# A change to a kernel

A Trainium2 kernel in Tile for eight cores. Each change is traced through the code before it is run; then its result is given, and at the end why.

## The inputs

From the reference program:

~~~python
D_MODEL = 1024
BATCH = 1
SEQ = 2048
DEPTH = 1
N_HEADS = 16
HEAD_DIM = D_MODEL // N_HEADS
N_MIXERS = 2
CHUNK = 64
LEFT_CHUNKS = 8
BAND = (LEFT_CHUNKS + 1) * CHUNK
REL_CLIP = 128
N_REL = (CHUNK - 1) + REL_CLIP + 1
Q_BLOCK = 128
D_FF = int(math.ceil(D_MODEL * 8 / 3 / 256) * 256)
N_A_LAYERS = (DEPTH + N_MIXERS - 1) // N_MIXERS
RMS_EPS = 1e-6
kernel_name = "hybrid_chunkattn_stickbreak_trunk"
_drawn_inputs = setup_float32
def setup_float32(seed: int = 0) -> dict:
    key = jax.random.key(0)
    ks = jax.random.split(key, 12)
    d, f = D_MODEL, D_FF
    nrm = lambda k, shape, fan: jax.random.normal(k, shape, jnp.float32) * (fan ** -0.5)
    gain = lambda k: 1.0 + 0.02 * jax.random.normal(k, (DEPTH, d), jnp.float32)
    return {
        "x": jax.random.normal(ks[0], (BATCH, SEQ, d), jnp.float32),
        "g_pre_mix": gain(ks[1]),
        "g_post_mix": gain(ks[2]),
        "w_qkv": nrm(ks[3], (DEPTH, d, 3 * d), d),
        "w_o": nrm(ks[4], (DEPTH, d, d), d),
        "rel_bias": 0.5 * jax.random.normal(ks[5], (N_A_LAYERS, N_HEADS, N_REL), jnp.float32),
        "g_pre_ffn": gain(ks[6]),
        "g_post_ffn": gain(ks[7]),
        "w_gate": nrm(ks[8], (DEPTH, d, f), d),
        "w_up": nrm(ks[9], (DEPTH, d, f), d),
        "w_down": nrm(ks[10], (DEPTH, f, d), f),
    }
def setup_float32(seed=0):
    import zlib
    import numpy as np
    out = dict(_drawn_inputs(seed))
    spreads = {}
    factors = {'g_post_mix': 3.414, 'g_pre_ffn': 3.305, 'g_post_ffn': 4.957}
    for name, (base, spread) in spreads.items():
        noise = np.random.default_rng([zlib.crc32(name.encode()), seed]).standard_normal(out[name].shape)
        drawn = base * np.exp(spread * noise) if base else spread * noise
        out[name] = __import__('jax').numpy.asarray(drawn.astype(out[name].dtype))
    for name, factor in factors.items():
        out[name] = (out[name] * factor).astype(out[name].dtype)
    return out
def setup_inputs():
    return {k: jnp.asarray(v).astype(jnp.bfloat16) for k, v in setup_float32(0).items()}
~~~

## The kernel

This version passes the check below.

~~~python
import numpy as np
import concourse.bass as bass
import concourse.tile as tile
from concourse import mybir
from concourse.libnrt import (
    PhysicalAddress,
    get_dma_mask_from_physical,
    logical_to_physical_core_id,
)
BF = mybir.dt.bfloat16
F32 = mybir.dt.float32
ACT = mybir.ActivationFunctionType
ALU = mybir.AluOpType
EPS = 1e-6
H = 16
FF = 2816
NF = 22
def input_shard_spec():
    return {"x": (None, ("core_a", "core_b", "hbm"), None)}
def _peer(arm, r):
    lg = arm.logical - arm.logical % 8 + r
    me = logical_to_physical_core_id(arm.logical, arm.node_id_4, trn_type="TRN2")
    phys = logical_to_physical_core_id(lg, arm.node_id_4, trn_type="TRN2")
    pa = PhysicalAddress.from_phys(phys)
    return dict(
        pid=pa.pnc,
        routing_id=pa.rid,
        dma_engine_mask=get_dma_mask_from_physical(me, phys),
    )
def _inc(arm, src):
    lg = arm.logical - arm.logical % 8 + src
    me = logical_to_physical_core_id(arm.logical, arm.node_id_4, trn_type="TRN2")
    phys = logical_to_physical_core_id(lg, arm.node_id_4, trn_type="TRN2")
    return bin(get_dma_mask_from_physical(phys, me)).count("1")
def kernel(tc, ins, outs):
    nc = tc.nc
    out = outs[0]
    x_d, wqkv_d, wo_d = ins["x"], ins["w_qkv"], ins["w_o"]
    GROUPS = [list(range(8))]
    POOL, SP = mybir.EngineType.Pool, mybir.EngineType.SP
    from contextlib import ExitStack
    es = ExitStack()
    with es:
        sb = es.enter_context(tc.sbuf_pool(name="sb", bufs=1))
        dr = es.enter_context(
            tc.tile_pool(name="dr", bufs=1, space=bass.MemoryType.DRAM)
        )
        ps = es.enter_context(tc.psum_pool(name="ps", bufs=1))
        def T(name, shape, dtype, offset):
            return sb.tile(shape, dtype, name=name, offset=offset)
        WK, WV, WQ, WO, GA, UP, REST = 0, 16384, 32768, 49152, 65536, 110592, 155648
        cur = [REST]
        def R(name, shape, dtype):
            n = int(np.prod(shape[1:])) * (4 if dtype == F32 else 2)
            o = cur[0]
            cur[0] += (n + 31) // 32 * 32
            t = T(name, shape, dtype, o)
            return t
        wk = T("wk", [128, 8, 1024], BF, WK)
        wv = T("wv", [128, 8, 1024], BF, WV)
        wq = T("wq", [128, 8, 1024], BF, WQ)
        wo = T("wo", [128, 8, 1024], BF, WO)
        x_sb = R("x_sb", [128, 2, 1024], BF)
        act0_off = cur[0]
        cur[0] += 5632
        hT = T("hT", [128, 8, 256], BF, act0_off)
        x2 = [x_sb[:, i, :] for i in range(2)]
        gpm = R("gpm", [128, 1024], BF)
        qbd_off = cur[0]
        qbd = R("qbd", [128, 2, 8, 2, 128], BF)
        kt_own = R("kt_own", [128, 8, 256], BF)
        kt_halo = R("kt_halo", [128, 2, 8, 256], BF)
        v_own = R("v_own", [128, 2, H, 65], BF)
        v_halo = R("v_halo", [128, 2, 2, H, 65], BF)
        eb_off = cur[0]
        eb = R("eb", [128, H, 2, 128], BF)
        ident = R("ident", [128, 128], BF)
        anti = R("anti", [128, 128], BF)
        gT = R("gT", [128, 16], F32)
        stat = R("stat", [128, 64], F32)
        mhalf = R("mhalf", [128, 1], F32)
        assert cur[0] <= 212800, cur[0]
        def after(inst, *others):
            for o in others:
                tc.add_manual_dep(
                    inst.ins, o.ins.name,
                    mybir.DependencyInfo(mybir.DependencyClass.Sync, mybir.DependencyReason.DATA),
                    reason="bound the loads in flight",
                )
        stream = []
        def load(dst, src, ahead=2, behind=None):
            d = nc.sync.dma_start(out=dst, in_=src)
            if behind is None and len(stream) >= ahead:
                behind = stream[-ahead]
            if behind is not None:
                after(d, behind)
            stream.append(d)
            return d
        rb = T("rb", [H, 192], BF, GA)
        ext = T("ext", [H, 384], BF, GA + 512)
        nb = T("nb", [H, 1], F32, GA + 2048)
        graw = T("graw", [16, 128], BF, GA + 4096)
        x_v = x_d[0].rearrange("(t p) c -> p t c", p=128)
        wqkv_v = wqkv_d[0].rearrange("(k p) c -> p k c", p=128)
        nc.sync.dma_start(out=x_sb[:, 0, :], in_=x_v[:, 0, :])
        nc.scalar.dma_start(out=x_sb[:, 1, :], in_=x_v[:, 1, :])
        nc.sync.dma_start(
            out=graw[0:8, :], in_=ins["g_pre_mix"][0].rearrange("(a b) -> a b", b=128)
        )
        nc.scalar.dma_start(
            out=graw[8:16, :], in_=ins["g_pre_ffn"][0].rearrange("(a b) -> a b", b=128)
        )
        for k0 in range(0, 8, 2):
            load(wk[:, k0 : k0 + 2, :], wqkv_v[:, k0 : k0 + 2, 1024:2048], 99)
        nc.gpsimd.dma_start(out=rb[:], in_=ins["rel_bias"][0])
        warm = T("warm", [128, 128], BF, UP + 4096)
        nc.vector.memset(warm[:], 0.0)
        nc.vector.memset(mhalf[:], -0.5)
        nc.gpsimd.memset(ext[:], 1.0)
        wps = ps.tile([128, 128], F32, name="wps", tag="acc", bufs=3)
        for _ in range(48):
            nc.tensor.matmul(wps[:], lhsT=warm[:], rhs=warm[:], start=True, stop=True)
        nc.gpsimd.memset(anti[:], 0.0)
        nc.gpsimd.affine_select(
            out=anti[:], in_=anti[:], compare_op=ALU.not_equal, fill=1.0, base=-127,
            pattern=[[1, 128]], channel_multiplier=1,
        )
        nc.gpsimd.memset(ident[:], 0.0)
        nc.gpsimd.affine_select(
            out=ident[:], in_=ident[:], compare_op=ALU.not_equal, fill=1.0, base=0,
            pattern=[[-1, 128]], channel_multiplier=1,
        )
        nstat = [0]
        def st_col():
            c = nstat[0]
            nstat[0] += 1
            return stat[:, c : c + 1]
        def rstd_of(last, first=None):
            r, e = st_col(), st_col()
            if first is None:
                nc.gpsimd.tensor_scalar(e, last, EPS, None, ALU.add)
            else:
                f = st_col()
                nc.gpsimd.tensor_scalar(f, first, EPS, None, ALU.add)
                nc.gpsimd.tensor_tensor(e, last, f, ALU.add)
            nc.gpsimd.tensor_tensor(r, e, mhalf[:], ALU.pow)
            return r
        sq = [T(f"sq{t}", [128, 1024], BF, UP + 2048 * t) for t in range(2)]
        dg = [T(f"dg{t}", [128, 128], F32, UP + 4608 + 512 * t) for t in range(2)]
        ones = T("ones", [128, 128], F32, UP + 5632)
        nc.vector.memset(ones[:], 1.0)
        rs = []
        for t in range(2):
            ms = st_col()
            if t == 0:
                nc.scalar.activation(sq[t][:], x_sb[:, t, :], ACT.Square, scale=1.0 / 32, accum_out=ms)
            else:
                nc.vector.scalar_tensor_tensor(
                    sq[t][:], x_sb[:, t, :], 1.0 / 1024, x_sb[:, t, :], ALU.mult, ALU.mult, accum_out=ms
                )
            rs.append(rstd_of(ms))
        nc.vector.tensor_scalar(nb[:], rb[:, 191:192], -1.0, None, ALU.mult)
        nc.scalar.activation(ext[:, 64:256], rb[:], ACT.Exp, bias=nb[:], scale=1.0)
        nc.gpsimd.tensor_copy(ext[:, 0:64], ext[:, 64:65].to_broadcast([H, 64]))
        ext_d = dr.tile([H, 384], BF, name="ext_d")
        nc.gpsimd.dma_start(out=ext_d[:], in_=ext[:])
        gps = ps.tile([128, 512], F32, name="gps", tag="o", bufs=2)
        nc.tensor.matmul(gps[:, 0:16], lhsT=graw[:], rhs=ident[0:16, 0:16], start=True, stop=True)
        nc.vector.tensor_copy(gT[:], gps[:, 0:16])
        for t in range(2):
            for k0 in (0, 4):
                tp = ps.tile([128, 4, 128], F32, name="tp", tag="st", bufs=3)
                for k in range(4):
                    nc.tensor.matmul(
                        tp[:, k, :], lhsT=x_sb[:, t, (k0 + k) * 128 : (k0 + k + 1) * 128],
                        rhs=anti[:], start=True, stop=True,
                    )
                if k0:
                    for k in range(4):
                        nc.scalar.activation(
                            hT[:, 4 + k, t * 128 : (t + 1) * 128], tp[:, k], ACT.Copy,
                            scale=gT[:, 4 + k : 5 + k],
                        )
                else:
                    nc.vector.tensor_tensor(
                        hT[:, k0 : k0 + 4, t * 128 : (t + 1) * 128], tp[:],
                        gT[:, k0 : k0 + 4].unsqueeze(2).to_broadcast([128, 4, 128]), ALU.mult,
                    )
        rps = ps.tile([128, 512], F32, name="rps", tag="o", bufs=2)
        rcol = R("rcol", [128, 2], F32)
        rbc = R("rbc", [128, 256], F32)
        for t in range(2):
            nc.vector.tensor_scalar(dg[t][:], anti[:], rs[t], None, ALU.mult)
            nc.tensor.matmul(rps[:, t * 128 : (t + 1) * 128], lhsT=ones[:], rhs=dg[t][:], start=True, stop=True)
            nc.tensor.matmul(rps[:, 256 + t : 257 + t], lhsT=dg[t][:], rhs=ones[:, 0:1], start=True, stop=True)
        nc.vector.tensor_copy(rbc[:], rps[:, 0:256])
        nc.vector.tensor_copy(rcol[:], rps[:, 256:258])
        for k0 in (0, 4):
            load(wv[:, k0 : k0 + 4, :], wqkv_v[:, k0 : k0 + 4, 2048:3072], behind=stream[1])
        exd = ext_d[:]
        for h0 in (0, 8):
            load(
                eb[:, h0 : h0 + 8],
                bass.AP(exd.tensor, exd.offset + 384 * h0, [[1, 128], [384, 8], [1, 256]]),
                99,
            )
        load(wq[:, :, 0:512], wqkv_v[:, :, 0:512], 99)
        load(wq[:, :, 512:1024], wqkv_v[:, :, 512:1024], 2)
        nc.gpsimd.memset(v_halo[:], 0.0)
        nc.vector.memset(kt_halo[:], 0.0)
        nc.gpsimd.memset(v_own[:, :, :, 64:65], 1.0)
        nc.gpsimd.memset(qbd[:], 0.0)
        wg = T("wg", [128, 8, FF], BF, GA)
        wu = T("wu", [128, 8, FF], BF, UP)
        wo_v = wo_d[0].rearrange("(k p) c -> p k c", p=128)
        for k0 in (0, 4):
            load(wo[:, k0 : k0 + 4], wo_v[:, k0 : k0 + 4], 1 if k0 == 0 else 2)
        load(gpm[:], ins["g_post_mix"][0].partition_broadcast(128))
        g_v = ins["w_gate"][0].rearrange("(k p) c -> p k c", p=128)
        u_v = ins["w_up"][0].rearrange("(k p) c -> p k c", p=128)
        for c0 in range(0, FF, 352):
            load(wg[:, :, c0 : c0 + 352], g_v[:, :, c0 : c0 + 352])
            load(wu[:, :, c0 : c0 + 352], u_v[:, :, c0 : c0 + 352])
        kacc = [
            ps.tile([128, 2, 256], F32, name="kacc", tag="acc" if j < 3 else "st", bufs=3) for j in range(4)
        ]
        for k0 in range(0, 8, 2):
            for dt in range(8):
                for k in range(k0, k0 + 2):
                    nc.tensor.matmul(
                        kacc[dt // 2][:, dt % 2, :], lhsT=wk[:, k, dt * 128 : (dt + 1) * 128],
                        rhs=hT[:, k, :], start=(k == 0 and dt % 2 == 0), stop=(k == 7), skip_group_check=True,
                    )
        for j in range(4):
            nc.vector.tensor_tensor(
                kt_own[:, 2 * j : 2 * j + 2, :], kacc[j][:], rbc[:].unsqueeze(1).to_broadcast([128, 2, 256]), ALU.mult
            )
        vacc = {}
        for i, (t, n) in enumerate(((0, 0), (0, 1), (1, 0), (1, 1))):
            vacc[t, n] = ps.tile([128, 512], F32, name="va", tag="st" if i < 2 else "acc", bufs=3)
        for k0 in (0, 4):
            for t, n in ((0, 0), (0, 1), (1, 0), (1, 1)):
                for k in range(k0, k0 + 4):
                    nc.tensor.matmul(
                        vacc[t, n][:], lhsT=hT[:, k, t * 128 : (t + 1) * 128],
                        rhs=wv[:, k, n * 512 : (n + 1) * 512], start=(k == 0), stop=(k == 7),
                    )
        for t, n in ((0, 0), (0, 1), (1, 0), (1, 1)):
            nc.scalar.activation(
                v_own[:, t, n * 8 : (n + 1) * 8, 0:64], vacc[t, n][:].rearrange("p (h d) -> p h d", d=64),
                ACT.Copy, scale=rcol[:, t : t + 1],
            )
        pieces = []
        for a in (0, 4):
            pieces.append((kt_own[:, a : a + 4, :], kt_halo, lambda d, a=a: kt_halo[:, d, a : a + 4, :]))
        for t in range(2):
            pieces.append((v_own[:, t], v_halo, lambda d, t=t: v_halo[:, d, t]))
        with tc.collective(
            replica_groups=GROUPS, shared_outs=[kt_halo[:], v_halo[:]], sems=4, alternate_barrier_sems=True
        ) as cc:
            for arm in tc.SwitchCoreId([POOL], n=256):
                rank = arm.logical % 8
                if rank == 7:
                    cc.wait_entry_barrier(synchronizes=[kt_halo[:], v_halo[:]])
                for i, (own, _, slot) in enumerate(pieces):
                    for d in (1, 2):
                        if rank + d < 8:
                            cc.remote_dma(
                                slot(2 - d), own, remote_sem=cc.sems[i], **_peer(arm, rank + d),
                            )
                for i, (_, _, slot) in enumerate(pieces):
                    inc = sum(_inc(arm, rank - d) for d in (1, 2) if rank - d >= 0)
                    if inc:
                        cc.wait_inc(
                            cc.sems[i], inc, acquire=[slot(0), slot(1)], expected_ns=(5000, 5000, 7000, 7000)[i]
                        )
        PB = [T(f"P{j}", [128, 5, 2, 128], BF, WV + 2560 * j if j < 6 else WK + 2560 * (j - 6)) for j in range(10)]
        On = T("On", [128, 1024], BF, WK + 10240)
        OT = T("OT", [128, 8, 128], BF, WK + 12288)
        mg = T("mg", [128, 1024], BF, WK + 14336)
        linv = [R(f"linv{i}", [128, H], F32) for i in range(2)]
        th = [R(f"th{j}", [128, 2, 128], F32) for j in range(2)]
        assert cur[0] <= 212880, cur[0]
        print("rest", cur[0])
        def q_proj(m):
            qa = ps.tile([128, 512], F32, name="qa", tag="acc", bufs=3)
            for k in range(8):
                nc.tensor.matmul(
                    qa[:, 0:256], lhsT=wq[:, k, m * 128 : (m + 1) * 128], rhs=hT[:, k, :],
                    start=(k == 0), stop=(k == 7),
                )
            qv = qa[:, 0:256].rearrange("p (t q) -> p t q", q=128)[:, :, ::-1]
            rv = rbc[:].rearrange("p (t q) -> p t q", q=128)[:, :, ::-1]
            for a in range(2):
                sl = slice(64 * a, 64 * a + 64)
                nc.vector.scalar_tensor_tensor(qbd[sl, :, m, a, :], qv[sl], 0.125, rv[sl], ALU.mult, ALU.mult)
        def kt_tile(i, m):
            if i < 4:
                return kt_halo[:, i // 2, m, (i % 2) * 128 : (i % 2 + 1) * 128]
            return kt_own[:, m, (i - 4) * 128 : (i - 3) * 128]
        def v_tile(i, h):
            if i < 4:
                return v_halo[:, i // 2, i % 2, h, :]
            return v_own[:, i - 4, h, :]
        npb = [0]
        pbuf = {}
        def scores(qt, m):
            P = pbuf[qt, m] = PB[npb[0] % 10]
            npb[0] += 1
            for lo, n in ((3, 2), (1, 2), (0, 1)):
                s = ps.tile([128, 2, 2, 128], F32, name="s", tag="st", bufs=3)
                for j in range(n):
                    nc.tensor.matmul(
                        s[:, j], lhsT=kt_tile(qt + lo + j, m), rhs=qbd[:, qt, m], start=True, stop=True,
                    )
                nc.scalar.activation(P[:, lo : lo + n], s[:, 0:n], ACT.Exp)
            ebv = eb[:, 2 * m : 2 * m + 2, ::-1, :].rearrange("p h t q -> p t h q")
            nc.vector.tensor_tensor(P[:, 3:5], P[:, 3:5], ebv, ALU.mult)
            nc.gpsimd.memset(P[64:128, 0, :, 64:128], 0.0)
        ops = {}
        def pv(qt, m):
            P = pbuf[qt, m]
            if m % 2 == 0:
                ops[qt] = ps.tile([128, 4, 65], F32, name="o", tag="o", bufs=2)
            o = ops[qt]
            for a in range(2):
                for i, t in enumerate((3, 4, 1, 2, 0)):
                    nc.tensor.matmul(
                        o[:, 2 * (m % 2) + a, :], lhsT=P[:, t, a, :], rhs=v_tile(qt + t, 2 * m + a),
                        start=(i == 0), stop=(i == 4),
                    )
            if m % 2:
                g = m // 2
                lv = linv[qt][:, 4 * g : 4 * g + 4]
                nc.vector.reciprocal(lv, o[:, :, 64:65].rearrange("p h o -> p (h o)"))
                nc.vector.tensor_tensor(
                    On[:, g * 256 : (g + 1) * 256].rearrange("p (h d) -> p h d", d=64),
                    o[:, :, 0:64], lv.unsqueeze(2).to_broadcast([128, 4, 64]), ALU.mult,
                )
        def out_proj(qt):
            for half in range(2):
                tp = ps.tile([128, 4, 128], BF, name="tpo", tag="acc", bufs=3)
                for k in range(4):
                    nc.tensor.transpose(tp[:, k, :], On[:, (4 * half + k) * 128 : (4 * half + k + 1) * 128], ident[:])
                nc.vector.tensor_copy(OT[:, 4 * half : 4 * half + 4], tp[:])
            parts = []
            for n in range(2):
                ma = ps.tile([128, 512], F32, name="ma", tag="acc", bufs=3)
                for k in range(8):
                    nc.tensor.matmul(
                        ma[:], lhsT=OT[:, k, :], rhs=wo[:, k, n * 512 : (n + 1) * 512],
                        start=(k == 0), stop=(k == 7),
                    )
                c = st_col()
                sl = slice(n * 512, (n + 1) * 512)
                nc.scalar.activation(h2[:, sl], ma[:], ACT.Square, scale=1.0 / 32, accum_out=c)
                nc.vector.tensor_tensor(mg[:, sl], ma[:], gpm[:, sl], ALU.mult)
                parts.append(c)
            r = rstd_of(parts[1], parts[0])
            nc.vector.scalar_tensor_tensor(x2[qt], mg[:], r, x_sb[:, qt, :], ALU.mult, ALU.add)
            c = st_col()
            nc.scalar.activation(h2[:], x2[qt], ACT.Square, scale=1.0 / 32, accum_out=c)
            r2 = rstd_of(c)
            nc.vector.tensor_scalar(h2[:], x2[qt], r2, None, ALU.mult)
        def ffn_in(qt):
            for half in range(2):
                tp2 = ps.tile([128, 4, 128], BF, name="tp2", tag="acc", bufs=3)
                for k in range(4):
                    nc.tensor.transpose(tp2[:, k, :], h2[:, (4 * half + k) * 128 : (4 * half + k + 1) * 128], ident[:])
                nc.vector.tensor_tensor(
                    h2T[qt][:, 4 * half : 4 * half + 4], tp2[:],
                    gT[:, 8 + 4 * half : 12 + 4 * half].unsqueeze(2).to_broadcast([128, 4, 128]), ALU.mult,
                )
        nth = [0]
        def ffn_up(rt, j):
            a = ps.tile([128, 2, 2, 128], F32, name="gu", tag="acc", bufs=3)
            for gi, w in enumerate((wg, wu)):
                for c in range(2):
                    f = 2 * j + c
                    for k in range(8):
                        nc.tensor.matmul(
                            a[:, gi, c, :], lhsT=w[:, k, f * 128 : (f + 1) * 128], rhs=h2T[rt][:, k, :],
                            start=(k == 0), stop=(k == 7),
                        )
            t = th[nth[0] % 2]
            nth[0] += 1
            nc.scalar.activation(t[:], a[:, 0], ACT.Tanh, scale=0.5)
            nc.vector.scalar_tensor_tensor(t[:], t[:], 1.0, a[:, 0], ALU.add, ALU.mult)
            nc.vector.scalar_tensor_tensor(
                act[rt][:, 2 * j : 2 * j + 2, :], t[:], 0.5, a[:, 1], ALU.mult, ALU.mult
            )
        def wdt(f):
            return (wd_k[:, f] if f < 8 else wd_v[:, f - 8] if f < 16 else wd_q[:, f - 16])
        def ffn_down(rt):
            order = list(range(16, NF)) + list(range(8, 16)) + list(range(8))
            parts = []
            for n in range(2):
                sl = slice(n * 512, (n + 1) * 512)
                ya = ps.tile([128, 512], F32, name="ya", tag="acc", bufs=3)
                for i, f in enumerate(order):
                    nc.tensor.matmul(
                        ya[:], lhsT=act[rt][:, f, :], rhs=wdt(f)[:, sl], start=(i == 0), stop=(i == NF - 1),
                    )
                c = st_col()
                nc.scalar.activation(junk3[:, sl], ya[:], ACT.Square, scale=1.0 / 32, accum_out=c)
                nc.vector.tensor_tensor(yg[:, sl], ya[:], gpf[:, sl], ALU.mult)
                parts.append(c)
            r = rstd_of(parts[1], parts[0])
            for n in range(2):
                sl = slice(n * 512, (n + 1) * 512)
                nc.vector.scalar_tensor_tensor(oo[rt][:, sl], yg[:, sl], r, x2[rt][:, sl], ALU.mult, ALU.add)
        def gather(rt):
            out_v = out[0].rearrange("(r t p) c -> p r t c", t=2, p=128)
            with tc.collective(
                replica_groups=GROUPS, shared_outs=[recv[rt][:]], sems=7, alternate_barrier_sems=True
            ) as cc:
                for arm in tc.SwitchCoreId([POOL, SP, mybir.EngineType.Activation], n=256):
                    rank = arm.logical % 8
                    if rank:
                        cc.remote_dma(
                            recv[rt][:, rank - 1], oo[rt][:],
                            remote_sem=cc.sems[rank - 1], **_peer(arm, 0),
                        )
                    else:
                        cc.wait_entry_barrier(synchronizes=[recv[rt][:]])
                        nc.sync.dma_start(out=out_v[:, 0, rt], in_=oo[rt][:])
                        for i, s in enumerate((6, 7, 4, 1, 5, 2, 3)):
                            cc.wait_inc(cc.sems[s - 1], _inc(arm, s), acquire=[recv[rt][:, s - 1]])
                            eng = nc.sync if i % 2 else nc.scalar
                            eng.dma_start(out=out_v[:, s, rt], in_=recv[rt][:, s - 1])
        for m in range(8):
            q_proj(m)
            if m == 1:
                nc.vector.memset(eb[0:64, :, 0, 0:64], 0.0)
            if m >= 3:
                scores(0, m - 3)
        for m in (5, 6, 7):
            scores(0, m)
        h2 = T("h2", [128, 1024], BF, WQ + 12288)
        h2T = [T("h2T0", [128, 8, 128], BF, WQ + 14336), None]
        act = [T("act0", [128, NF, 128], BF, act0_off), None]
        d_v = ins["w_down"][0].rearrange("(f p) c -> p f c", p=128)
        wd_q = T("wd_q", [128, 6, 1024], BF, WQ)
        for f in range(0, 6, 2):
            load(wd_q[:, f : f + 2], d_v[:, 16 + f : 18 + f])
        for m in range(8):
            pv(0, m)
            if m < 5:
                scores(1, m)
        out_proj(0)
        scores(1, 5)
        pv(1, 0)
        pv(1, 1)
        scores(1, 6)
        pv(1, 2)
        pv(1, 3)
        scores(1, 7)
        ffn_in(0)
        ffn_up(0, 0)
        pv(1, 4)
        pv(1, 5)
        ffn_up(0, 1)
        pv(1, 6)
        pv(1, 7)
        ju = 2
        out_proj(1)
        h2T[1] = T("h2T1", [128, 8, 128], BF, eb_off + 5632)
        for j in range(ju, 9):
            ffn_up(0, j)
        ffn_in(1)
        wd_v = T("wd_v", [128, 8, 1024], BF, WV)
        for f in range(0, 8, 2):
            load(wd_v[:, f : f + 2], d_v[:, 8 + f : 10 + f])
        wd_k = T("wd_k", [128, 8, 1024], BF, WK)
        for f in range(0, 8, 2):
            load(wd_k[:, f : f + 2], d_v[:, f : f + 2])
        act[1] = T("act1", [128, NF, 128], BF, eb_off)
        gpf = T("gpf", [128, 1024], BF, qbd_off + 5632)
        load(gpf[:], ins["g_post_ffn"][0].partition_broadcast(128))
        oo = [T(f"oo{i}", [128, 1024], BF, qbd_off + 7680 + 2048 * i) for i in range(2)]
        yg = T("yg", [128, 1024], BF, qbd_off + 11776)
        junk3 = T("junk3", [128, 1024], BF, qbd_off + 13824)
        recv = [T("recv0", [128, 7, 1024], BF, WO), None]
        ffn_up(0, 9)
        ffn_up(0, 10)
        for j in range(NF // 2):
            ffn_up(1, j)
        ffn_down(0)
        gather(0)
        recv[1] = T("recv1", [128, 7, 1024], BF, GA)
        ffn_down(1)
        gather(1)
~~~

## The check

Each version is built for the chip and then run in the instruction-level simulator with its race detector on. The run must end, and the outputs must be finite and agree with the reference within bounds. A version can fail by a data race, a semaphore race, a deadlock, NaN or inf, wrong values, a read of memory that it has not written, or a refusal by the build. The simulator fills memory that was never written with NaN and refuses most reads of bytes that still belong to an earlier tile. Tile gives a tile its slot at its first write; tiles of one tag take their slots in the order in which the code first writes them, while other ready work may be reordered; a deadlock over slots is found when the kernel is built. The race detector takes semaphore waits and drains, with what follows from them, as order. Queue order serves between TensorE's matmuls and transposes, except in the row-tile case below; on another engine it does not order a compute instruction's write after an earlier compute instruction's read, whatever the distance. It also counts as data races, when nothing orders them, two engines on one PSUM bank and 32-partition quadrant, reads included; two matmuls from different row tiles of one tiling mode into one bank and quadrant; and two Pool instructions in which different Q7 cores both read or both write the same 16 partitions, the cores being counted from each operand's start partition. A wait on an engine's compute instruction covers its earlier compute instructions. Most reads of SBUF or PSUM bytes last written under another tensor's name are refused, padding included.

## Change 1, to the kernel above

~~~diff
--- before.py
+++ after.py
@@ -131,6 +131,7 @@
             pattern=[[-1, 128]], channel_multiplier=1,
         )
         nstat = [0]
+        rstd_last = []
         def st_col():
             c = nstat[0]
             nstat[0] += 1
@@ -143,7 +144,7 @@
                 f = st_col()
                 nc.gpsimd.tensor_scalar(f, first, EPS, None, ALU.add)
                 nc.gpsimd.tensor_tensor(e, last, f, ALU.add)
-            nc.gpsimd.tensor_tensor(r, e, mhalf[:], ALU.pow)
+            rstd_last[:] = [nc.gpsimd.tensor_tensor(r, e, mhalf[:], ALU.pow)]
             return r
         sq = [T(f"sq{t}", [128, 1024], BF, UP + 2048 * t) for t in range(2)]
         dg = [T(f"dg{t}", [128, 128], F32, UP + 4608 + 512 * t) for t in range(2)]
@@ -186,15 +187,6 @@
                         hT[:, k0 : k0 + 4, t * 128 : (t + 1) * 128], tp[:],
                         gT[:, k0 : k0 + 4].unsqueeze(2).to_broadcast([128, 4, 128]), ALU.mult,
                     )
-        rps = ps.tile([128, 512], F32, name="rps", tag="o", bufs=2)
-        rcol = R("rcol", [128, 2], F32)
-        rbc = R("rbc", [128, 256], F32)
-        for t in range(2):
-            nc.vector.tensor_scalar(dg[t][:], anti[:], rs[t], None, ALU.mult)
-            nc.tensor.matmul(rps[:, t * 128 : (t + 1) * 128], lhsT=ones[:], rhs=dg[t][:], start=True, stop=True)
-            nc.tensor.matmul(rps[:, 256 + t : 257 + t], lhsT=dg[t][:], rhs=ones[:, 0:1], start=True, stop=True)
-        nc.vector.tensor_copy(rbc[:], rps[:, 0:256])
-        nc.vector.tensor_copy(rcol[:], rps[:, 256:258])
         for k0 in (0, 4):
             load(wv[:, k0 : k0 + 4, :], wqkv_v[:, k0 : k0 + 4, 2048:3072], behind=stream[1])
         exd = ext_d[:]
@@ -205,11 +197,49 @@
                 99,
             )
         load(wq[:, :, 0:512], wqkv_v[:, :, 0:512], 99)
-        load(wq[:, :, 512:1024], wqkv_v[:, :, 512:1024], 2)
-        nc.gpsimd.memset(v_halo[:], 0.0)
+        load(wq[:, :, 512:1024], wqkv_v[:, :, 512:1024], behind=stream[5])
+        after(nc.gpsimd.memset(v_halo[:], 0.0), rstd_last[0])
         nc.vector.memset(kt_halo[:], 0.0)
         nc.gpsimd.memset(v_own[:, :, :, 64:65], 1.0)
         nc.gpsimd.memset(qbd[:], 0.0)
+        kacc = [
+            ps.tile([128, 2, 256], F32, name="kacc", tag="acc" if j < 3 else "st", bufs=3) for j in range(4)
+        ]
+        for k0 in range(0, 8, 2):
+            for dt in range(8):
+                for k in range(k0, k0 + 2):
+                    nc.tensor.matmul(
+                        kacc[dt // 2][:, dt % 2, :], lhsT=wk[:, k, dt * 128 : (dt + 1) * 128],
+                        rhs=hT[:, k, :], start=(k == 0 and dt % 2 == 0), stop=(k == 7), skip_group_check=True,
+                    )
+        rps = ps.tile([128, 512], F32, name="rps", tag="o", bufs=2)
+        rcol = R("rcol", [128, 2], F32)
+        rbc = R("rbc", [128, 256], F32)
+        for t in range(2):
+            nc.vector.tensor_scalar(dg[t][:], anti[:], rs[t], None, ALU.mult)
+            nc.tensor.matmul(rps[:, t * 128 : (t + 1) * 128], lhsT=ones[:], rhs=dg[t][:], start=True, stop=True)
+            nc.tensor.matmul(rps[:, 256 + t : 257 + t], lhsT=dg[t][:], rhs=ones[:, 0:1], start=True, stop=True)
+        nc.vector.tensor_copy(rbc[:], rps[:, 0:256])
+        nc.vector.tensor_copy(rcol[:], rps[:, 256:258])
+        for j in range(4):
+            nc.vector.tensor_tensor(
+                kt_own[:, 2 * j : 2 * j + 2, :], kacc[j][:], rbc[:].unsqueeze(1).to_broadcast([128, 2, 256]), ALU.mult
+            )
+        vacc = {}
+        for i, (t, n) in enumerate(((0, 0), (0, 1), (1, 0), (1, 1))):
+            vacc[t, n] = ps.tile([128, 512], F32, name="va", tag="st" if i < 2 else "acc", bufs=3)
+        for k0 in (0, 4):
+            for t, n in ((0, 0), (0, 1), (1, 0), (1, 1)):
+                for k in range(k0, k0 + 4):
+                    nc.tensor.matmul(
+                        vacc[t, n][:], lhsT=hT[:, k, t * 128 : (t + 1) * 128],
+                        rhs=wv[:, k, n * 512 : (n + 1) * 512], start=(k == 0), stop=(k == 7),
+                    )
+        for t, n in ((0, 0), (0, 1), (1, 0), (1, 1)):
+            nc.scalar.activation(
+                v_own[:, t, n * 8 : (n + 1) * 8, 0:64], vacc[t, n][:].rearrange("p (h d) -> p h d", d=64),
+                ACT.Copy, scale=rcol[:, t : t + 1],
+            )
         wg = T("wg", [128, 8, FF], BF, GA)
         wu = T("wu", [128, 8, FF], BF, UP)
         wo_v = wo_d[0].rearrange("(k p) c -> p k c", p=128)
@@ -221,35 +251,6 @@
         for c0 in range(0, FF, 352):
             load(wg[:, :, c0 : c0 + 352], g_v[:, :, c0 : c0 + 352])
             load(wu[:, :, c0 : c0 + 352], u_v[:, :, c0 : c0 + 352])
-        kacc = [
-            ps.tile([128, 2, 256], F32, name="kacc", tag="acc" if j < 3 else "st", bufs=3) for j in range(4)
-        ]
-        for k0 in range(0, 8, 2):
-            for dt in range(8):
-                for k in range(k0, k0 + 2):
-                    nc.tensor.matmul(
-                        kacc[dt // 2][:, dt % 2, :], lhsT=wk[:, k, dt * 128 : (dt + 1) * 128],
-                        rhs=hT[:, k, :], start=(k == 0 and dt % 2 == 0), stop=(k == 7), skip_group_check=True,
-                    )
-        for j in range(4):
-            nc.vector.tensor_tensor(
-                kt_own[:, 2 * j : 2 * j + 2, :], kacc[j][:], rbc[:].unsqueeze(1).to_broadcast([128, 2, 256]), ALU.mult
-            )
-        vacc = {}
-        for i, (t, n) in enumerate(((0, 0), (0, 1), (1, 0), (1, 1))):
-            vacc[t, n] = ps.tile([128, 512], F32, name="va", tag="st" if i < 2 else "acc", bufs=3)
-        for k0 in (0, 4):
-            for t, n in ((0, 0), (0, 1), (1, 0), (1, 1)):
-                for k in range(k0, k0 + 4):
-                    nc.tensor.matmul(
-                        vacc[t, n][:], lhsT=hT[:, k, t * 128 : (t + 1) * 128],
-                        rhs=wv[:, k, n * 512 : (n + 1) * 512], start=(k == 0), stop=(k == 7),
-                    )
-        for t, n in ((0, 0), (0, 1), (1, 0), (1, 1)):
-            nc.scalar.activation(
-                v_own[:, t, n * 8 : (n + 1) * 8, 0:64], vacc[t, n][:].rearrange("p (h d) -> p h d", d=64),
-                ACT.Copy, scale=rcol[:, t : t + 1],
-            )
         pieces = []
         for a in (0, 4):
             pieces.append((kt_own[:, a : a + 4, :], kt_halo, lambda d, a=a: kt_halo[:, d, a : a + 4, :]))
@@ -412,22 +413,26 @@
         def gather(rt):
             out_v = out[0].rearrange("(r t p) c -> p r t c", t=2, p=128)
             with tc.collective(
-                replica_groups=GROUPS, shared_outs=[recv[rt][:]], sems=7, alternate_barrier_sems=True
+                replica_groups=GROUPS, shared_outs=[recv[rt][:]], sems=14, alternate_barrier_sems=True
             ) as cc:
                 for arm in tc.SwitchCoreId([POOL, SP, mybir.EngineType.Activation], n=256):
                     rank = arm.logical % 8
                     if rank:
-                        cc.remote_dma(
-                            recv[rt][:, rank - 1], oo[rt][:],
-                            remote_sem=cc.sems[rank - 1], **_peer(arm, 0),
-                        )
+                        for n in range(2):
+                            cc.remote_dma(
+                                recv[rt][:, rank - 1, n], oo[rt][:, n * 512 : (n + 1) * 512],
+                                remote_sem=cc.sems[2 * rank - 2 + n], **_peer(arm, 0),
+                            )
                     else:
                         cc.wait_entry_barrier(synchronizes=[recv[rt][:]])
                         nc.sync.dma_start(out=out_v[:, 0, rt], in_=oo[rt][:])
-                        for i, s in enumerate((6, 7, 4, 1, 5, 2, 3)):
-                            cc.wait_inc(cc.sems[s - 1], _inc(arm, s), acquire=[recv[rt][:, s - 1]])
-                            eng = nc.sync if i % 2 else nc.scalar
-                            eng.dma_start(out=out_v[:, s, rt], in_=recv[rt][:, s - 1])
+                        for n in range(2):
+                            for i, s in enumerate((6, 7, 4, 1, 5, 2, 3)):
+                                cc.wait_inc(cc.sems[2 * s - 2 + n], _inc(arm, s), acquire=[recv[rt][:, s - 1, n]])
+                                eng = nc.sync if (i + n) % 2 else nc.scalar
+                                eng.dma_start(
+                                    out=out_v[:, s, rt, n * 512 : (n + 1) * 512], in_=recv[rt][:, s - 1, n]
+                                )
         for m in range(8):
             q_proj(m)
             if m == 1:
@@ -480,13 +485,13 @@
         oo = [T(f"oo{i}", [128, 1024], BF, qbd_off + 7680 + 2048 * i) for i in range(2)]
         yg = T("yg", [128, 1024], BF, qbd_off + 11776)
         junk3 = T("junk3", [128, 1024], BF, qbd_off + 13824)
-        recv = [T("recv0", [128, 7, 1024], BF, WO), None]
+        recv = [T("recv0", [128, 7, 2, 512], BF, WO), None]
         ffn_up(0, 9)
         ffn_up(0, 10)
         for j in range(NF // 2):
             ffn_up(1, j)
         ffn_down(0)
         gather(0)
-        recv[1] = T("recv1", [128, 7, 1024], BF, GA)
+        recv[1] = T("recv1", [128, 7, 2, 512], BF, GA)
         ffn_down(1)
         gather(1)
~~~

### Trace

1. Hunks in order.
   - `rstd_last = []`: a new Python list, no memory.
   - `rstd_last[:] = [nc.gpsimd.tensor_tensor(r, e, mhalf[:], ALU.pow)]`: keeps the handle of the last pow on Pool.
   - The `rps`/`rcol`/`rbc` block leaves its place before the `wv` loads.
   - The second `wq` load takes `behind=stream[5]`. The `v_halo` memset gets an edge from `rstd_last[0]`. The blocks for `kacc`, `rps`, `kt_own` and `vacc` now stand before the `wg`/`wu` tiles and the `wo` loads (tags `acc`, `st`, `o`).
   - The old `kacc`/`vacc` block after the weight loads goes.
   - `gather`: `sems=14`, each sender issues two half-row remote DMAs, and the root does 14 waits and 14 stores of received halves.
   - `recv0` and `recv1` become `[128, 7, 2, 512]`.

2. `rstd_last`. Does the handle exist at `after(nc.gpsimd.memset(v_halo[:], 0.0), rstd_last[0])`? `rstd_of` ran for t=0 and t=1 in `rs.append(rstd_of(ms))`, well above, so index 0 holds the pow of t=1. The slice assignment mutates the outer list, so no scoping fault arises. `after` reads `.ins` and `.ins.name`, which engine builders return as `dma_start` does. The edge goes from an earlier Pool instruction to a later one. The pow waits on `accum_out` from Scalar or Vector, whose inputs are the `x_sb` loads, and on the Vector memset of `mhalf`. None of these depends on `v_halo`, so no cycle forms. Later calls replace the element, but nothing reads it again.

3. `behind=stream[5]`. Counting `stream`: the `wk` loop appends indices 0 to 3 (k0 = 0, 2, 4, 6), `wv` appends 4 and 5, `eb` 6 and 7, the first `wq` half 8. `stream[5]` is the second `wv` load, an earlier DMA; formerly `stream[-2]` was index 7. The change only loosens throttling. The bytes at WQ have no earlier user, and `q_proj` still depends on the load by data. The next load, `wo` at k0=0 with ahead 1, takes `stream[-1]`, index 9. Closed.

4. SBUF offsets after the move of `R("rcol")` and `R("rbc")`. Between `mhalf` and `linv` these are the only `R` calls, before and after, in the same order. Offsets are therefore identical, and the assert on 212880 sees the same sum.

5. Do `dg`, `ones`, `sq` or `graw` get overwritten before the moved reads? `dg` lies at UP+4608 to UP+5632 and `ones` at UP+5632 to UP+6144, inside `wu` (UP to UP+45056). The moved lines `nc.vector.tensor_scalar(dg[t][:], anti[:], rs[t], None, ALU.mult)` and the two matmuls on `dg` and `ones` still precede `wu = T("wu", ...)` and its loads in the code. The loads thus become later writers, and Tile makes them wait for the reads. `graw`, `rb` and `ext` under `wg` are read still earlier. Had the `rps` block landed after the `wu` loads, this would have failed; it did not.

6. Who writes the operands of the moved blocks? `hT` is filled for all eight k and both t by the `tp` loop (k0=0 by Vector, k0=4 by Scalar). `wk` is loaded by indices 0 to 3 and `wv` by 4 and 5, all above. `rbc` and `rcol` are copied from `rps` before `kt_own` and the `v_own` activations read them. `rps` columns 0:256 and 256:258 are all written: t=0 writes 0:128 and 256, t=1 writes 128:256 and 257. Every read lies within these.

7. Accumulation flags. For bank `kacc[0]`: dt=0,k=0 starts, k=1 adds; dt=1,k=0 has no start and finds clear bits, so it overwrites; later k0 passes add. This is the idiom the Trainium skill's PSUM page gives, with `first_mm` only on the first matmul of a bank. Could the `rps` starts clear `kacc` bits? `rps` has tag `o` and its own bank, and its own matmuls are complete single-shot groups, so cleared bits lose nothing.

8. PSUM slots. There are 3+3+2 = 8 banks.
   - `acc`: `wps`, `kacc[0..2]`, then two `va`. `kacc[2]` takes the slot of `wps`, freed when the warm matmuls end.
   - `st`: four `tp`, `kacc[3]`, two `va`, with the `tp` tiles freed by the `hT` writes.
   - `o`: `gps`, `rps`, then the `o` tiles.
   
   The new question is a deadlock. The `kacc` matmuls now stand before those of `rps` in the code, and the release of `kacc` needs `rbc`, hence `rps`. `rps` needs the second `o` slot, which is free, `ones`, and `dg`, which needs `anti` and `rs`. Nothing there wants an `acc` or `st` slot. Next, va[1,0] and va[1,1] want `acc` slots held by `kacc`. They come after the `rps` matmuls in code, and those need nothing from `va`. The first-write order within each tag is unchanged: `kacc` before `va`, `gps` before `rps`. No cycle.

9. Vector and Pool neighbours. The Vector stream now holds the `kt_halo` memset before the `dg` scalings; no bytes are shared. Pool's `qbd`, `v_own[..., 64:65]` and `v_halo` memsets keep their order. The `v_own` activations write 0:64 of each head, disjoint from the ones column, and pieces ship after both writers through Tile's dependencies. The `kt_own` multiplies take one PSUM input and one SBUF input, legal for VectorE.

10. `gather` senders. rank 1 uses sems 0 and 1, rank 4 uses 6 and 7, rank 7 uses 12 and 13: all below 14, and each has a single source and a single DMA. Destination `recv[rt][:, rank - 1, n]` is `[128, 512]`, and so is `oo[rt][:, n * 512 : (n + 1) * 512]`. The partition dimension stays dim 0 with 128 rows. Two halves cover 1024 columns.

11. Root waits. For n=0, s=6: sem 10, `_inc(arm, 6)`, acquire slot 5 half 0. Last trip, n=1, s=3: sem 5, slot 2 half 1. Is the count per half right? `_inc` counts the engines in the mask between the two cores, independent of size, and `remote_dma` uses that mask for each half. The 128-row outer dim is what the halo pieces also present, with the same count per transfer. Since each half has its own semaphore, one half's early engine increments cannot satisfy the other's wait; the DMA page of the Trainium skill warns of exactly that sharing, and the change avoids it.

12. Root stores. `out_v[:, s, rt, n * 512 : (n + 1) * 512]` is `[128, 512]`, matched to the acquired half. The pairs (s, n) are disjoint, and rank 0's row is stored whole from `oo`. The engine parity `(i + n) % 2` only chooses between two listed engines, SP and Activation. Each store reads only the half named in the acquire just before it.

13. Semaphore count and reuse. 4 + 14 + 14 = 32 even if none is recycled, with Tile's 27, against the 256 on the core, of which some are reserved. How the builder recycles them is left out and decides nothing printed here: the barrier and `alternate_barrier_sems` remain.

14. `recv` bytes: 7·2·512·2 = 14336, the same as 7·1024·2. `recv0` stays inside WO's 16384 bytes, after `out_proj(1)` reads `wo`; `recv1` stays at GA, after `ffn_up(1, j)` has read `wg`. Every byte that is read is received under the same name.

15. Weighing. No fault survived. The riskiest new access is the root's store of a half row, closed by `cc.wait_inc(cc.sems[2 * s - 2 + n], _inc(arm, s), acquire=[recv[rt][:, s - 1, n]])`. Second is the `dg`/`ones` reads under `wu`, closed by their place before its loads. What remains is an unseen limit on collective semaphores. The forecast is a pass.

Verdict before the run: it passes the check (chance of passing: 88 in 100).

### Result

The version passed the check.

## Why change 1 passed

A near version deadlocked:

~~~text
concourse.bass_interp.DeadlockException: Deadlock detected!
Tile va_360 (needed by I-370, InstMatmult from kernel.py::245) is waiting for a slot of tag 'acc' of pool 'ps' (bufs=3); all of that tag's slots are held by kacc_275, kacc_276, kacc_277.
Tile wu_255 (needed by I-260, InstDMACopy from kernel.py::92) is waiting for a slot of tag 'offset=110592 bytes=45056 bufs=1 align_bytes=32' of pool 'sb' (bufs=1); live tiles on the bytes of that tag's free slots: ones_198.
Tile wd_q_3208 (needed by I-3209, InstDMACopy from kernel.py::92) is waiting for a slot of tag 'offset=32768 bytes=12288 bufs=1 align_bytes=32' of pool 'sb' (bufs=1); live tiles on the bytes of that tag's free slots: wq_104.
[cut]
~~~

From that version to this one:

~~~diff
--- before.py
+++ after.py
@@ -203,15 +203,4 @@
         nc.gpsimd.memset(v_own[:, :, :, 64:65], 1.0)
         nc.gpsimd.memset(qbd[:], 0.0)
-        wg = T("wg", [128, 8, FF], BF, GA)
-        wu = T("wu", [128, 8, FF], BF, UP)
-        wo_v = wo_d[0].rearrange("(k p) c -> p k c", p=128)
-        for k0 in (0, 4):
-            load(wo[:, k0 : k0 + 4], wo_v[:, k0 : k0 + 4], 1 if k0 == 0 else 2)
-        load(gpm[:], ins["g_post_mix"][0].partition_broadcast(128))
-        g_v = ins["w_gate"][0].rearrange("(k p) c -> p k c", p=128)
-        u_v = ins["w_up"][0].rearrange("(k p) c -> p k c", p=128)
-        for c0 in range(0, FF, 352):
-            load(wg[:, :, c0 : c0 + 352], g_v[:, :, c0 : c0 + 352])
-            load(wu[:, :, c0 : c0 + 352], u_v[:, :, c0 : c0 + 352])
         kacc = [
             ps.tile([128, 2, 256], F32, name="kacc", tag="acc" if j < 3 else "st", bufs=3) for j in range(4)
@@ -252,4 +241,15 @@
                 ACT.Copy, scale=rcol[:, t : t + 1],
             )
+        wg = T("wg", [128, 8, FF], BF, GA)
+        wu = T("wu", [128, 8, FF], BF, UP)
+        wo_v = wo_d[0].rearrange("(k p) c -> p k c", p=128)
+        for k0 in (0, 4):
+            load(wo[:, k0 : k0 + 4], wo_v[:, k0 : k0 + 4], 1 if k0 == 0 else 2)
+        load(gpm[:], ins["g_post_mix"][0].partition_broadcast(128))
+        g_v = ins["w_gate"][0].rearrange("(k p) c -> p k c", p=128)
+        u_v = ins["w_up"][0].rearrange("(k p) c -> p k c", p=128)
+        for c0 in range(0, FF, 352):
+            load(wg[:, :, c0 : c0 + 352], g_v[:, :, c0 : c0 + 352])
+            load(wu[:, :, c0 : c0 + 352], u_v[:, :, c0 : c0 + 352])
         pieces = []
         for a in (0, 4):
~~~

The place most easily broken is where the late reads of `ones` and `dg` stand against the tiles that take their bytes. `ones` lies at UP+5632 and `dg` at UP+4608 and UP+5120, inside `wu = T("wu", [128, 8, FF], BF, UP)`, which covers UP to UP+45056. A tile gets its slot at its first write, here the first `wu` load.

In the near version the `wg`/`wu` loads stood before the `kacc` and `rps` blocks, so reads of `ones` came after the first write of `wu`. The message names that half: `wu_255` waits at offset 110592 on the live tile `ones_198`. It also shows `va_360` waiting for `acc` slots held by three `kacc` tiles. Those are released by the `kt_own` multiplies, which read `rbc`, copied from `rps`, whose matmuls read `ones`. That the blocked `wu` load holds those readers back is likely; the message does not print that link.

In this version the only lines that differ put the `wg` and `wu` tiles and the `wo`, `gpm`, `wg` and `wu` loads after the last `v_own` activation, so `matmul(rps[...], lhsT=ones[:], ...)` precedes the first `wu` load and `ones` can be released. Part of the deciding rule, slot at first write with live tiles blocking it, comes from the check's text and the message; the rest is likely that `dg`, on the same bytes, is first written after `wu` in the near version's code.

On a chip. No chip run of this version is shown, and a pass in the simulator leaves that open.

The trace in hindsight. The forecast was right. Step 5 decided it: it put `dg` and `ones` inside `wu` and found their reads ahead of the `wu` loads, and it said that the other order would fail. Step 8 listed the `acc` tiles and found no cycle, but did not tie that to `wu`.

Step 3's "only loosens throttling" says more than the code shows: the second `wq` load now waits for load 5 where it waited for load 7, and load 7, issued with ahead 99, has no edge to load 5, so one wait is swapped for another; nothing in the verdict rests on it. Step 11 reasoned that `_inc` is independent of transfer size; the code computes it from the mask alone, and the pass settles the half-row counts in the simulator. Step 13 rested on left-out builder lines about semaphores; the pass settles that 14 per collective is accepted.

To carry over. When moving a block of reads later in a kernel with tiles placed at overlapping offsets, check that every read of the old tile still stands in the code before the first write of the tile that takes its bytes, or at least needs nothing that must come after that first write, such as the first write of another tile on the same bytes that stands later in the code.
